# A change to a kernel

A Trainium2 kernel in raw Bass. Each change is traced through the code before it is run; then its result is given, and at the end why.

## The inputs

From the reference program:

~~~python
D_MODEL = 1024
BATCH = 1
SEQ = 1024
DEPTH = 1
D_MIX = D_MODEL
N_BRANCH = 3
LRU_HEADS = 4
LRU_BLOCK = D_MIX // LRU_HEADS
LRU_CONV_WIDTH = 4
LRU_C = 8.0
HGRN_HEADS = 8
HGRN_DK = D_MIX // HGRN_HEADS
HGRN_DV = D_MIX // HGRN_HEADS
HGRN_CHUNK = 64
GATE_CLIP = 30.0
CONF_WIDTH = 31
MEM_LEN = 256
XA_HEADS = 4
XA_HEAD_DIM = D_MODEL // XA_HEADS
D_FF = 4 * D_MODEL
EPS = 1e-6
IN_SPLIT_SIZES = (D_MIX, D_MIX,
                  D_MIX, D_MIX, D_MIX, D_MIX,
                  D_MIX, D_MIX,
                  N_BRANCH * D_MODEL)
N_IN = sum(IN_SPLIT_SIZES)
kernel_name = "hybrid_rglru_hgrn2_conformer_block"
~~~

The reference program's inputs, by name, type and shape:

~~~text
x: float32 [1, 1024, 1024]
mem: float32 [1, 256, 1024]
hgrn_lower_bounds: float32 [1, 1024]
norm_pre_mix: float32 [1, 1024]
norm_post_mix: float32 [1, 1024]
w_in: float32 [1, 1024, 11264]
lru_conv_w: float32 [1, 4, 1024]
lru_conv_b: float32 [1, 1024]
lru_wx: float32 [1, 4, 256, 256]
lru_bx: float32 [1, 1024]
lru_wa: float32 [1, 4, 256, 256]
lru_ba: float32 [1, 1024]
lru_lambda: float32 [1, 1024]
hgrn_norm_g: float32 [1, 128]
conf_dw_w: float32 [1, 31, 1024]
conf_dw_b: float32 [1, 1024]
conf_ln_g: float32 [1, 1024]
conf_ln_b: float32 [1, 1024]
w_branch: float32 [1, 3, 1024, 1024]
w_mix_out: float32 [1, 1024, 1024]
norm_pre_xa: float32 [1, 1024]
norm_post_xa: float32 [1, 1024]
mem_norm_g: float32 [1, 1024]
xa_wq: float32 [1, 1024, 1024]
xa_wkv: float32 [1, 1024, 2048]
xa_wo: float32 [1, 1024, 1024]
norm_pre_mlp: float32 [1, 1024]
norm_post_mlp: float32 [1, 1024]
mlp_w1: float32 [1, 1024, 4096]
mlp_w2: float32 [1, 4096, 1024]
~~~

## The kernel

This version passes the check below. Parts that the changes do not touch are left out, as marked.

~~~python
from contextlib import ExitStack
import concourse.bass as bass
from concourse import mybir
F32 = mybir.dt.float32
F32R = mybir.dt.float32r
U8 = mybir.dt.uint8
ACT = mybir.ActivationFunctionType
ALU = mybir.AluOpType
AX_X = mybir.AxisListType.X
P = 128
D = 1024
T = 1024
M = 256
KB = D // P
# ... lines 15 to 26 left out
XA_SCALE = float(D // XA_HEADS) ** -0.5
# ... lines 28 to 40 left out
N_GATE = N_HG + 4 * KB
N_BR = N_GATE + 3 * KB
N_MIX = N_BR + 2 * 3 * KB
# ... lines 44 to 47 left out
W_BR = N_BR
# ... lines 49 to 53 left out
BR_ORDER = ((0, 0), (1, 0), (0, 1), (1, 1), (2, 0), (2, 1))
# ... lines 55 to 60 left out
    def at(self, ins):
        ins.then_inc(self.sem, 1)
        self.k += 1
        return self.base + self.k
# ... lines 65 to 67 left out
        self.per, self.start, self.before = per, start, self.base + self.k
    def body(self, i):
        self.base, self.k = self.before + (i - self.start) * self.per, 0
    def end(self, n):
        assert self.k == self.per, (self.k, self.per)
        self.base, self.k = self.before + (n - self.start) * self.per, 0
def runs(eng, n, peel=1):
    yield from range(peel)
    with eng.Fori(peel, n) as i:
        yield i
def first(i):
    return type(i) is int and i == 0
def build(nc, xT, memT, wall, lru_gates, params, masks, ident_in, out):
    with ExitStack() as ctx:
        def sem(name):
            return ctx.enter_context(nc.semaphore(name))
        def sems(name, n=2):
            return [sem(f"{name}{i}") for i in range(n)]
        origin = -(-nc.sbuf_base // 64) * 64
        def at(name, offset, shape, dt=F32):
            return nc.alloc_sbuf_tensor_at(name, shape, dt, offset=origin + offset)
        ROW = T * 4
        HROW = HALF * 4
        ident = at("ident", 0, [P, P])
        ones = at("ones", 512, [P, P])
        par = at("par", 1472, [P, KB, NP])
        der = at("der", 1472 + 4 * KB * NP, [P, 16, KB])
        small = at("small", 1472 + 4 * KB * NP + 512, [P, 16])
        WGT = 1472 + 4 * KB * NP + 512 + 64
        w_raw = at("w_raw", WGT, [P, 2, KB, P])
        w_hi = at("w_hi", WGT + 2 * ROW, [P, 2, KB, P], F32R)
        w_lo = at("w_lo", WGT + 4 * ROW, [P, 2, KB, P], F32R)
        w_kv = at("w_kv", WGT + 2 * ROW, [P, 4, KB, P])
        KV_SLOT = (0, 2, 1, 3)
        M0 = N_CONF // 2
        HT = WGT + 6 * ROW
        h_hi = at("h_hi", HT, [P, KB, T], F32R)
        h_lo = at("h_lo", HT + KB * ROW, [P, KB, T], F32R)
        xsq = at("xsq", HT + 14 * ROW, [P, 2, T])
        CONV = HT + 16 * ROW
        PAD = CW - 1
        UB = (T + PAD + 2) * 4
        ub = [at(f"ub{p}", CONV + p * UB, [P, T + PAD]) for p in range(2)]
        sigb = at("sigb", CONV + 2 * UB, [P, T])
        cout = at("cout", CONV + 2 * UB + 3 * ROW, [P, T])
        gbuf = at("gbuf", CONV + 2 * UB + 4 * ROW, [P, T])
        lvmask = at("lvmask", CONV + 2 * UB + 3 * ROW, [P, LEVELS, HALF], U8)
        cmu = at("cmu", CONV + 2 * UB + 5 * ROW, [P, T])
        crs = at("crs", CONV + 2 * UB + 6 * ROW, [P, T])
        ARENA = CONV + 2 * UB + 7 * ROW
        kv_sb = [at(f"kv{i}", CONV + 2 * i * ROW, s, F32R) for i, s in
                 enumerate(([P, KB, M], [P, KB, M], [P, MT, D], [P, MT, D]))]
# ... lines 120 to 125 stand in the diff
        x_sb = at("x_sb", ARENA, [P, KB, T])
        mem = at("mem", ARENA + 8 * ROW, [P, KB, M])
        mem_g = at("mem_g", ARENA + 10 * ROW, [P, KB, M])
        k_t = at("k_t", ARENA + 12 * ROW, [P, 2, M])
        m_rt = at("m_rt", ARENA + 12 * ROW + 2 * M * 4, [P, MT])
        m_id = at("m_id", ARENA + 13 * ROW, [P, MT, P])
        mem_sq = at("mem_sq", ARENA + 14 * ROW, [P, KB, M])
        x_acc = at("x_acc", ARENA + 16 * ROW, [P, T])
        x_r = at("x_r", ARENA + 17 * ROW, [P, T])
        m_acc = at("m_acc", ARENA + 18 * ROW, [P, M])
        m_r = at("m_r", ARENA + 18 * ROW + 1024, [P, M])
        ht = at("ht", ARENA + 14 * ROW, [P, 2, T])
        LXB = (T + 2 * LW) * 4
        lxb = [at(f"lxb{p}", ARENA + p * LXB, [P, T + LW - 1]) for p in range(2)]
        L = ARENA + 2 * LXB
        lxc = at("lxc", L, [P, 2, T])
        lxc_hi = at("lxc_hi", L + 2 * ROW, [P, 2, T], F32R)
        lxc_lo = at("lxc_lo", L + 4 * ROW, [P, 2, T], F32R)
        ltanh = at("ltanh", L + 2 * ROW, [P, 2, T])
        ldec = at("ldec", L + 4 * ROW, [P, 2, T])
        lg_raw = at("lg_raw", L + 6 * ROW, [P, 2, 2, 2 * P])
        lg_hi = at("lg_hi", L + 7 * ROW, [P, 2, 2, 2 * P], F32R)
        lg_lo = at("lg_lo", L + 8 * ROW, [P, 2, 2, 2 * P], F32R)
        lgx = at("lgx", L + 9 * ROW, [P, 2, T])
        lga = at("lga", L + 11 * ROW, [P, 2, T])
        lsq = at("lsq", L + 13 * ROW, [P, 2, T])
        lgel = at("lgel", L + 15 * ROW, [P, 2, T])
        TOP = L + 17 * ROW
        assert origin + TOP <= nc.sbuf_usable_end, (origin + TOP, nc.sbuf_usable_end)
        names = ("zc", "sp", "sn", "f", "b", "k", "q", "qp2", "kp", "kp2", "vt", "vtok", "gg", "attn",
                 "kr", "krt", "qpf", "state", "osq")
        hg = {}
        for i, name in enumerate(names):
            hg[name] = at(f"hg_{name}", ARENA + i * ROW, [P, T])
        hqp = [at(f"hg_qp{i}", ARENA + (7, 19)[i // 2] * ROW + i % 2 * HROW, [P, HALF]) for i in range(4)]
        hkp = [at(f"hg_kp{i}", ARENA + (8 + i // 2) * ROW + i % 2 * HROW, [P, HALF]) for i in range(3)]
        hg["qs"] = at("hg_qs", CONV, [P, T])
        hg["nw"] = at("hg_nw", CONV + 2 * UB + 6 * ROW, [P, T])
        assert ROW <= UB
        hg["oc"] = at("hg_oc", CONV + 2 * UB + ROW, [P, T])
        hg["rt"] = at("hg_rt", CONV + 2 * UB + 2 * ROW, [P, T])
        yb_hi = [at(f"yb_hi{s}", ARENA + s * 8 * ROW, [P, KB, HALF], F32R) for s in range(2)]
        yb_lo = [at(f"yb_lo{s}", ARENA + s * 8 * ROW + 4 * ROW, [P, KB, HALF], F32R) for s in range(2)]
        yst = [at(f"yst{i}", ARENA + (16 + i) * ROW, [P, 2, HALF]) for i in range(2)]
        nt = [at(f"nt{i}", ARENA + (17 - i) * ROW, [P, 2, HALF]) for i in range(2)]
        xs_mix = at("xs_mix", ARENA + 8 * ROW, [P, 4, 2, HALF])
        xs_xa = at("xs_xa", HT + 12 * ROW, [P, 4, 2, HALF])
        xs_end = at("xs_end", HT, [P, 4, 2, HALF])
        xs_of = (xs_mix, xs_mix, xs_xa, xs_xa, xs_xa, xs_end)
# ... lines 175 to 177 left out
        hx_hi = [at(f"hx_hi{h}", HT + h * 8 * ROW, [P, KB, HALF], F32R) for h in range(2)]
        hx_lo = [at(f"hx_lo{h}", HT + h * 8 * ROW + 4 * ROW, [P, KB, HALF], F32R) for h in range(2)]
        kh, kl = (at(f"k_{s}", HT + 2 * i * ROW, [P, KB, M], F32R) for i, s in enumerate(("hi", "lo")))
        vh, vl = (at(f"v_{s}", HT + (4 + 2 * i) * ROW, [P, MT, D], F32R) for i, s in enumerate(("hi", "lo")))
# ... lines 182 to 185 left out
        xa = ctx.enter_context(nc.psum_tensor("xa", [P, T], F32))
        xb = ctx.enter_context(nc.psum_tensor("xb", [P, T], F32))
        cacc = [xa, xb]
# ... lines 189 to 195 left out
        stat = [xa[:, h * HALF:(h + 1) * HALF] for h in range(2)]
# ... lines 197 to 202 left out
        conv_d = dram("conv_d", [KB, P, T])
# ... lines 204 to 206 left out
        x_d = dram("x_d", [D, T])
        branch_d = (lru_d, hgrn_d, conv_d)
        def half_pair(d, t, h):
            return d[bass.ds(t, 2), :, h * HALF:(h + 1) * HALF].rearrange("t p n -> p t n")
# ... lines 211 to 224 left out
        mm_done = sem("mm_done")
        evac = sems("evac")
        dve_step, act_step = sem("dve_step"), sem("act_step")
# ... lines 228 to 234 left out
        conv_done, conv_stored, glu_stored, glu_loaded = sem("conv_done"), sem("conv_stored"), sem("glu_stored"), sems("glu_loaded")
# ... lines 236 to 245 left out
        gate_stored = sems("gate_stored")
        csum_ready, cmean_mm, cmean_ready, cdev_ready, cdev_sq, cvar_ready, cvar_mm, cstd_ready = (
            sem(s) for s in ("csum_ready", "cmean_mm", "cmean_ready", "cdev_ready", "cdev_sq",
                             "cvar_ready", "cvar_mm", "cstd_ready"))
        cdev_loaded, y_loaded = sems("cdev_loaded", KB // 2), sems("y_loaded")
# ... lines 251 to 271 left out
        def _(pe):
# ... lines 273 to 295 left out
            def half_pair(m, r, hi, lo, between=None):
                for u in range(2):
                    if u and between:
                        between()
                    pe.wait_ge(w_split, 2 * (m - M0) + u + 1)
                    pe.wait_ge(evac[u], max(m - 1, N_BR // 2) if type(m) is int else m - 1)
                    product(u, half_bank(u, r), hi, lo).then_inc(mm_done, 1)
            def half_tiles(m0, hi, lo):
                with pe.Fori(m0 // 2, m0 // 2 + 2) as i:
                    for r in range(2):
                        half_pair(2 * i + r, r, hi, lo)
# ... lines 307 to 330 left out
            nc.tensor.matmul(xa[:, 0:M], ones[:], m_acc[:], start=True, stop=True).then_inc(mem_stat, 1)
# ... lines 332 to 354 left out
            with pe.Fori(0, KB // 2) as b:
# ... lines 356 to 362 left out
                for p in range(2):
                    for g, acc in enumerate((xa, xb)):
# ... lines 365 to 392 left out
            def keys_turn(h):
                pe.wait_ge(kr_ready, h)
                pe.wait_ge(vtok_done, h)
                in_order(NCH - 1, lambda slot, ch: nc.tensor.transpose(xa[:, slot], hg["kr"][:, ch], ident[:])).then_inc(ktr_done, 1)
            def chunk_states(h):
                pe.wait_ge(krt_done, h)
                in_order(NCH - 1, lambda slot, ch: nc.tensor.matmul(
                    xa[:, slot], hg["krt"][:, slot], hg["vtok"][:, ch], start=True, stop=True)).then_inc(ds_done, 1)
# ... lines 401 to 410 left out
            def head_stat(h):
                pe.wait_ge(osq_done, h)
                for n in range(2):
                    cols = slice(n * HALF, (n + 1) * HALF)
                    mm = nc.tensor.matmul(xa[:, cols], ones[:], hg["osq"][:, cols], start=True, stop=True)
# ... lines 416 to 427 left out
                half_of(1, 0)
                head_output(h)
                half_of(1, 1).then_inc(mm_done, 1)
                head_stat(h)
            for h in runs(pe, KB):
                m = N_HG // 2 + 2 * h
                if first(h):
                    full_tile(m, 0)
                    full_tile(m, 1)
                else:
                    tiles_beside_tail(m, h)
                take(m + 1, 0)
                half_of(0, 0)
                if first(h):
                    half_of(0, 1).then_inc(mm_done, 1)
                pe.wait_ge(evac[1], m + 1)
                if not first(h):
                    pe.wait_ge(oc_done, h)
                per_chunk(NCH, lambda c, ch: nc.tensor.matmul(
                    xb[:, ch], hg["k"][:, ch], hg["q"][:, ch], start=True, stop=True)).then_inc(diag_done, 1)
                if first(h):
                    take(m + 1, 1)
                    quarter_of(1, 0, 0)
                    level(h, 1)
                else:
                    half_of(0, 1).then_inc(mm_done, 1)
                    level(h, 1)
                    take(m + 1, 1)
                    quarter_of(1, 0, 0)
                level(h, 2)
                quarter_of(1, 0, 1)
                level(h, 3)
                quarter_of(1, 1, 0)
                level(h, 4)
                quarter_of(1, 1, 1).then_inc(mm_done, 1)
                level(h, 5)
                pe.wait_ge(evac[0], m + 2)
                if not first(h):
                    pe.wait_ge(hy_ready, h)
                per_chunk(NCH, lambda c, ch: nc.tensor.transpose(xa[:, ch], hg["vt"][:, ch], ident[:])).then_inc(vtr_done, 1)
            tiles_beside_tail(N_GATE // 2, KB)
            with pe.Fori(N_GATE // 2 + 1, N_BR // 2) as m:
                full_tile(m, 0)
                full_tile(m, 1)
            def all_tokens_sum(acc, ready, count, done):
                pe.wait_ge(ready, count)
                for n in range(2):
                    cols = slice(n * HALF, (n + 1) * HALF)
                    mm = nc.tensor.matmul(xa[:, cols], ones[:], acc[:, cols], start=True, stop=True)
# ... lines 477 to 490 stand in the diff
                pe.wait_ge(nacc_ready[h], q)
                if c < 4:
                    nc.tensor.matmul(stat[h], ones[:], nacc[h][:], start=True, stop=True).then_inc(nstat_done[h], 1)
                    return
                nc.tensor.matmul(stat[h], ones[:], nacc[h][:], start=True, stop=False)
                pe.wait_ge(ysq_done, KB * (h + 1))
                nc.tensor.matmul(stat[h], ones[:], sqm[:, 1], start=False, stop=True).then_inc(nstat_done[h], 1)
            def pre_stat(c):
                h, q = c % 2, 2 * (c // 2) + 2
                pe.wait_ge(nacc_ready[h], q)
                nc.tensor.matmul(stat[h], ones[:], nacc[h][:], start=True, stop=True).then_inc(nstat_done[h], 1)
            def half_stage(n0, hi, lo, c=None):
                m = n0 // 2
                half_pair(m, 0, hi, lo, (lambda: post_stat(c)) if c is not None else None)
                for j in range(1, 4):
                    half_pair(m + j, j % 2, hi, lo)
                if c is not None and c < 3:
                    pre_stat(c)
            pe.wait_ge(mg_split, 8)
            half_stage(N_MIX, hx_hi[0], hx_lo[0])
            pe.wait_ge(mg_split, 16)
            half_stage(N_MIX + KB, hx_hi[1], hx_lo[1], 0)
            pe.wait_ge(hx_split, 4)
            half_stage(N_Q, hx_hi[0], hx_lo[0], 1)
            pe.wait_ge(hx_split, 8)
            def scores(i):
                h, hd = divmod(i, XA_HEADS)
                for st in range(ST):
                    c = i * ST + st
                    if c >= ST:
                        pe.wait_ge(exp_done, c - ST + 1)
                    rows = slice(st * P, (st + 1) * P)
                    for k in range(2):
                        t = 2 * hd + k
                        mm = mm3(score_bank(st), yb_hi[h][:, t, rows], yb_lo[h][:, t, rows], kh[:, t], kl[:, t], k == 0, k == 1)
                    mm.then_inc(sc_done, 1)
            def probs_turn(i):
                pe.wait_ge(p_ready, ST * (i + 1))
                for mt in range(MT):
                    for st in range(ST):
                        at0 = mt * HALF + st * P
                        mm = nc.tensor.transpose(xa[:, at0:at0 + P], prob[i % 2][:, st, mt * P:(mt + 1) * P], ident[:])
                mm.then_inc(tr_done, 1)
            def values(i):
                pe.wait_ge(pt_split, i + 1)
                if i == 0:
                    pe.wait_ge(v_loaded, 32)
                    for u in range(2):
                        pe.wait_ge(evac[u], N_WO // 2)
# ... lines 540 to 555 left out
            for j in range(3):
                half_pair((N_Q + KB) // 2 + j, j % 2, hx_hi[1], hx_lo[1])
            half_pair(N_WO // 2 - 1, 1, hx_hi[1], hx_lo[1], first_scores)
# ... lines 559 to 566 left out
            half_pair(N_WO // 2, 0, yb_hi[0], yb_lo[0], last_but_one)
            values(7)
            pe.wait_ge(o_split, 14)
            for j in range(1, 4):
                half_pair(N_WO // 2 + j, j % 2, yb_hi[0], yb_lo[0])
            pe.wait_ge(o_split, 16)
            half_stage(N_WO + KB, yb_hi[1], yb_lo[1], 2)
            for h in range(2):
                n0 = N_MLP + h * 2 * FFB * KB
                pe.wait_ge(hx_split, 8 + 4 * (h + 1))
                for kind, b in MLP_ORDER:
                    if kind == "up" and b == 0:
                        half_stage(n0, yb_hi[h], yb_lo[h], 3 + h)
                    elif kind == "up":
                        half_tiles(n0 // 2, yb_hi[h], yb_lo[h])
# ... lines 582 to 589 left out
        def _(dve):
            v = nc.vector
            s = Steps(dve, dve_step)
            def done(ins):
                s.wait(s.at(ins))
# ... lines 595 to 598 left out
            def newton(y, t, total, scale):
                done(v.scalar_tensor_tensor(t, total, EPS / scale, t, ALU.add, ALU.mult))
                return v.scalar_tensor_tensor(y, t, 1.5, y, ALU.subtract, ALU.mult)
# ... lines 602 to 626 left out
            done(newton(m_r[:], m_acc[:], xa[:, 0:M], 1.0 / D))
# ... lines 628 to 685 left out
            done(newton(x_r[:], x_acc[:], xb[:], 1.0 / D))
# ... lines 687 to 701 left out
            def conv_taps(src, c, taps, base):
                for j in taps:
                    w = pc(c, CONF_W + j)
                    acc = cacc[j % 2][:]
                    if j == CW - 1:
                        s.wait(base + j - 1)
                        ins = v.scalar_tensor_tensor(cout[:], src[:, j:j + T], w, acc, ALU.mult, ALU.add)
# ... lines 709 to 717 left out
            def cout_free(q, stored):
                if stored:
                    dve.wait_ge(conv_stored, 16 * q)
            def conv_end(q, stored, last, even=cout, odd=cacc[1]):
                s.wait(last)
                add(cout[:], even[:], odd[:]).then_inc(conv_done, 1)
# ... lines 724 to 726 left out
                add(cmu[:], cmu[:], cout[:]).then_inc(csum_ready, 1)
# ... lines 728 to 826 left out
            def states(h):
                dve.wait_ge(ylru_stored, 16 * KB // 2)
                dve.wait_ge(ds_done, h)
                done(v.tensor_copy(hg["state"][:, 0:CHUNK], xa[:, 0:CHUNK]))
                for c in range(1, NCH - 1):
                    ch = slice(c * CHUNK, (c + 1) * CHUNK)
                    end = TIME_ORDER[c] * CHUNK + (CHUNK - 1 if c < NCH // 2 else 0)
                    ins = v.scalar_tensor_tensor(hg["state"][:, ch], hg["state"][:, (c - 1) * CHUNK:c * CHUNK],
                                                 f[:, end:end + 1], xa[:, ch], ALU.mult, ALU.add)
# ... lines 836 to 842 left out
            def normed_output(h, gated):
                dve.wait_ge(hrt_done, h)
                done(newton(hg["rt"][:], hg["nw"][:], xa[:], 1.0 / P))
# ... lines 846 to 902 left out
            with dve.Fori(1, KB) as h:
                s.body(h)
                head(h)
            s.end(KB)
            scores_out(KB - 1, LEVELS)
            states(KB)
            normed_output(KB, gated_output(KB, N_GATE // 2))
            dve.wait_ge(glu_loaded[0], 16)
            cout_free(KB // 2 - 1, True)
            last = conv_taps(ub[1], KB - 2, range(CW), s.base + s.k)
            conv_end(KB // 2 - 1, True, last)
            def centred(p):
                idx, j = divmod(p, 4)
                h = BR_ORDER[idx][1]
                cols = slice(h * HALF, (h + 1) * HALF)
                dve.wait_ge(cdev_ready, KB)
                dve.wait_ge(y_split, p - 1)
                for u in range(2):
                    mul(yst[p % 2][:, u], cdev[:, 2 * j + u, cols], crs[:, cols]).then_inc(y_pre, 1)
            def split_branch(p):
                idx, j = divmod(p, 4)
                dve.wait_ge(y_hi_done, p + 1)
                low(yb_lo[idx % 2][:, 2 * j:2 * j + 2], yst[p % 2][:], yb_hi[idx % 2][:, 2 * j:2 * j + 2]).then_inc(y_split, 1)
            v.memset(ub[0][:, 0:PAD], 0.0)
            done(v.memset(crs[:], 0.0))
            for i in range(KB // 2):
                dve.wait_ge(glu_loaded[1 - i % 2], 16 * ((i + 1) // 2) + 16)
                cout_free(i + KB // 2, True)
                base = s.base + s.k
                if i < KB // 2 - 1:
                    last = conv_taps(ub[i % 2], 2 * i + 1, range(CW), base)
                else:
                    conv_taps(ub[i % 2], 2 * i + 1, range(9), base)
                    split_branch(i - 1)
                    conv_taps(ub[i % 2], 2 * i + 1, range(9, 25), base)
                    split_branch(i)
                    last = conv_taps(ub[i % 2], 2 * i + 1, range(25, CW), base)
                conv_end(i + KB // 2, True, last)
                if 0 < i < KB // 2 - 1:
                    split_branch(i - 1)
            def mixed_low(q):
                h, j = BR_ORDER[q // 4][1], q % 4
                for u in range(2):
                    t = 2 * j + u
                    dve.wait_ge(mg_hi_done, KB * h + t + 1)
                    low(hx_lo[h][:, t], macc[h][:, t], hx_hi[h][:, t]).then_inc(mg_split, 1)
            def deviations(j):
                dve.wait_ge(cdev_loaded[j], 16)
                for u in range(2):
# ... lines 952 to 958 stand in the diff
                    add(crs[:], crs[:], buf[:]).then_inc(cvar_ready, 1)
            for q in range(24):
                idx, j = divmod(q, 4)
                br, h = BR_ORDER[idx]
                m = N_BR // 2 + q
                slot = gst[q % 2]
                if q < 20:
                    if BR_ORDER[idx + 1][0] == 2:
                        centred(q + 4)
                    split_branch(q + 4)
                dve.wait_ge(g_loaded[q % 2], 16 * (q // 2) + 16)
                for u in range(2):
                    dve.wait_ge(mm_done, 2 * m + u + 1)
                    out_ = slot[:, u] if br else macc[h][:, 2 * j + u]
                    mul(out_, half_bank(u, q % 2), slot[:, u]).then_inc(evac[u], 1)
                if br:
                    if br == 2:
                        dve.wait_ge(g_used, sums_to(4 * BR_ORDER.index((1, h)) + j))
                    for u in range(2):
# ... lines 978 to 994 stand in the diff
                for u in range(2):
                    t = 2 * j + u
                    if t == 0:
                        continue
                    dve.wait_ge(sq_done, KB * c + t + 1)
                    if t > 1:
                        dve.wait_ge(sum_used, 6 * c + t - 1)
                    if t < KB - 1:
                        add(sums[h], sums[h], sqm[:, u]).then_inc(sum_used, 1)
                    else:
                        add(nacc[h][:], sums[h], sqm[:, u]).then_inc(nacc_ready[h], 1)
            def root(c, q):
                h = c % 2
                dve.wait_ge(nrt_done[h], q)
                done(newton(rn[h][:], nacc[h][:], stat[h], 1.0 / D))
            def residual(c, j):
                h = c % 2
                pair = xx[h][:, 2 * j:2 * j + 2]
                if c < 4:
                    if j == 0:
                        for u in range(2):
                            dve.wait_ge(evac[u], (N_MIX, N_MIX + KB, N_WO, N_WO + KB)[c] // 2 + 4)
                    both = rn[h][:].rearrange("p (o n) -> p o n", o=1).to_broadcast([P, 2, HALF])
                    last = s.at(mul(pair, pair, both))
                else:
                    for u in range(2):
                        t = 2 * j + u
                        last = s.at(scaled(xx[h][:, t], xx[h][:, t], par[:, t, G_POST_MLP:G_POST_MLP + 1], rn[h][:]))
                s.wait(last)
                dve.wait_ge(xs_loaded[j], 16 * (c + 1))
                sub(pair, xs_of[c][:, j], pair).then_inc(x_new, 1)
            def pre_low(c, j):
                h, gain = c % 2, (G_PRE_XA, G_PRE_MLP)[c // 2]
                hi, lo = ((hx_hi, hx_lo), (yb_hi, yb_lo))[c // 2]
                for u in range(2):
                    t = 2 * j + u
                    dve.wait_ge(hn_hi_done, KB * c + t + 1)
                    ins = v.scalar_tensor_tensor(lo[h][:, t], xx[h][:, t], par[:, t, gain:gain + 1], hi[h][:, t].bitcast(F32),
                                                 ALU.mult, ALU.subtract)
                ins.then_inc(hx_split, 1)
            def pre_sums(c, j):
                h = c % 2
                sq = nt[j % 2]
                dve.wait_ge(xnsq_done, 4 * c + j + 1)
                if j == 0:
                    ins = add(sums[h], sq[:, 0], sq[:, 1])
                else:
                    dve.wait_ge(xn_used, 3 * c + j)
                    done(add(sums[h], sums[h], sq[:, 0]))
# ... lines 1044 to 1069 left out
            def query_out(h, t):
                dve.wait_ge(q_hi_done, KB * h + t + 1)
                low(yb_lo[h][:, t], half_bank(t % 2, t // 2 % 2), yb_hi[h][:, t]).then_inc(evac[t % 2], 1)
# ... lines 1073 to 1110 left out
            def value_low(i, dt):
                h, hd = divmod(i, XA_HEADS)
                dve.wait_ge(o_hi_done, 2 * i + dt + 1)
                low(yb_lo[h][:, 2 * hd + dt], value_bank(i, dt), yb_hi[h][:, 2 * hd + dt]).then_inc(o_split, 1)
# ... lines 1115 to 1117 left out
            for i in range(2 * XA_HEADS):
                more = i + 2 < 2 * XA_HEADS
                dve.wait_ge(pt_hi_done, i + 1)
                low(pt_lo[:], xa[:].rearrange("p (m n) -> p m n", m=MT), pt_hi[:]).then_inc(pt_split, 1)
# ... lines 1122 to 1207 left out
        def _(act):
            a = nc.scalar
            s = Steps(act, act_step)
            def done(ins):
                s.wait(s.at(ins))
            def copy(out, x, scale=1.0):
                return a.activation(out, x, ACT.Copy, scale=scale)
            def rsqrt(y, t, x, scale):
                done(a.activation(y, x, ACT.Abs_reciprocal_sqrt, bias=eps, scale=scale))
                return a.activation(t, y, ACT.Square, scale=(scale / 2) ** 0.5)
# ... lines 1218 to 1221 left out
            rsqrt(m_r[:], m_acc[:], xa[:, 0:M], 1.0 / D).then_inc(mem_rt, 1)
# ... lines 1223 to 1239 left out
            rsqrt(x_r[:], x_acc[:], xb[:], 1.0 / D).then_inc(x_rt, 1)
# ... lines 1241 to 1260 left out
            for b in runs(act, KB // 2):
# ... lines 1262 to 1274 left out
                for p in range(2):
                    for g, (out_, acc, bias) in enumerate(((lgx, xa, LRU_BX), (lga, xb, LRU_BA))):
# ... lines 1277 to 1288 left out
            def state_keys(h):
                act.wait_ge(ktr_done, h)
                last = (NCH - 1) * CHUNK
                copy(hg["krt"][:, 0:last], xa[:, 0:last]).then_inc(krt_done, 1)
# ... lines 1293 to 1301 left out
            def output_norm(h):
                act.wait_ge(hstat_done, h)
                rsqrt(hg["rt"][:], hg["nw"][:], xa[:], 1.0 / P).then_inc(hrt_done, 1)
            def head(h):
# ... lines 1306 to 1320 left out
                ins.then_inc(evac[0], 1)
                act.wait_ge(lv_ready, LEVELS * h + 1)
                act.wait_ge(mm_done, 2 * m + 4)
                a.activation(hg["sp"][:], ps[1][:], ACT.Sigmoid).then_inc(hsigg, 1)
                act.wait_ge(vtr_done, h + 1)
                copy(hg["vtok"][:], xa[:]).then_inc(vtok_done, 1)
            act.wait_ge(glu_stored, 16 * (KB // 2 + 1))
            head(0)
            s.loop(1, start=1)
            with act.Fori(1, KB) as h:
                s.body(h)
                head(h)
            s.end(KB)
            state_keys(KB)
            def branch_high(p):
                idx, j = divmod(p, 4)
                y = yst[p % 2]
                if BR_ORDER[idx][0] == 2:
                    for u in range(2):
                        act.wait_ge(y_pre, KB * BR_ORDER[idx][1] + 2 * j + u + 1)
                        c = 2 * j + u
                        last = s.at(a.activation(y[:, u], y[:, u], ACT.Silu, bias=pc(c, CONF_LB), scale=pc(c, CONF_G)))
                    s.wait(last)
                else:
                    act.wait_ge(y_loaded[p % 2], 16 * (p // 2 + 1))
                copy(yb_hi[idx % 2][:, 2 * j:2 * j + 2], y[:]).then_inc(y_hi_done, 1)
            for i in range(4):
                for r in range(3):
                    for u, buf in enumerate((sigb, gbuf)):
                        m = N_GATE // 2 + 3 * i + r
                        if r or not first(i):
                            act.wait_ge(gate_stored[u], 48 * i + 16 * r)
                        act.wait_ge(mm_done, 2 * m + u + 1)
                        a.activation(buf[:], ps[u][:], ACT.Sigmoid).then_inc(evac[u], 1)
                        if first(i) and r == 0:
                            (output, output_norm)[u](KB)
                    if r == 1:
                        branch_high(i)
            def mixed_high(q):
                h, j = BR_ORDER[q // 4][1], q % 4
                for u in range(2):
                    t = 2 * j + u
                    act.wait_ge(g_used, sums_to(q - 1) + u + 1)
                    copy(hx_hi[h][:, t], macc[h][:, t]).then_inc(mg_hi_done, 1)
            for q in range(24):
                idx, j = divmod(q, 4)
                if idx and j == 0:
                    act.wait_ge(mm_done, N_BR + KB * idx)
                if q < 20:
                    branch_high(q + 4)
# ... lines 1371 to 1390 stand in the diff
                m = (N_MIX, N_MIX + KB, N_WO, N_WO + KB)[c] // 2 + j
                if j == 0 and c < 2:
                    act.wait_ge(mg_split, KB * (c + 1))
                elif j == 0:
                    act.wait_ge(hx_split, 4 * (c - 1))
                    act.wait_ge(nacc_ready[h], 2)
                    act.wait_ge(x_stored, 16 * 8)
                for u in range(2):
                    t = 2 * j + u
                    act.wait_ge(mm_done, 2 * m + u + 1)
                    if t > 2:
                        act.wait_ge(sum_used, 6 * c + t - 2)
                    elif t and c:
                        act.wait_ge(nacc_ready[1 - h], 2 * ((c - 1) // 2) + 1)
                    a.activation(sqm[:, u] if t else sums[h], half_bank(u, j % 2), ACT.Square).then_inc(sq_done, 1)
                    a.activation(xx[h][:, t], half_bank(u, j % 2), ACT.Identity, scale=par[:, t, gain:gain + 1]).then_inc(evac[u], 1)
            def norm_root(c, q):
                h = c % 2
                act.wait_ge(nstat_done[h], q)
                rsqrt(rn[h][:], nacc[h][:], stat[h], 1.0 / D).then_inc(nrt_done[h], 1)
            def load_residual(c, j):
                act.dma_start(xs_of[c][:, j], rows_pair(xT if c < 2 else x_d, j, c % 2)).then_inc(xs_loaded[j], 16)
            def new_x(c, j):
                h = c % 2
                act.wait_ge(x_new, 4 * c + j + 1)
                pair = xx[h][:, 2 * j:2 * j + 2]
                if c >= 4:
                    act.dma_start(rows_pair(out, j, h), pair).then_inc(out_stored, 16)
                    return
                act.dma_start(rows_pair(x_d, j, h), pair).then_inc(x_stored, 16)
                if c % 2 == 0:
                    load_residual(c + 1, j)
                gain, hi = (G_PRE_XA, G_PRE_MLP)[c // 2], (hx_hi, yb_hi)[c // 2][h]
                for u in range(2):
                    t = 2 * j + u
                    a.activation(hi[:, t], xx[h][:, t], ACT.Identity, scale=par[:, t, gain:gain + 1]).then_inc(hn_hi_done, 1)
                if j > 1:
                    act.wait_ge(xn_used, 3 * c + j - 1)
                elif c:
                    act.wait_ge(nacc_ready[1 - h], 2 * ((c - 1) // 2) + 2)
                a.activation(nt[j % 2][:], pair, ACT.Square).then_inc(xnsq_done, 1)
            def chain(c, pair):
                q = 2 * (c // 2) + 1
                norm_root(c, q)
                pair(0)
                new_x(c, 0)
                new_x(c, 1)
                if c % 2:
                    pair(1)
                new_x(c, 2)
# ... lines 1441 to 1457 left out
            def query_high(h, t):
                act.wait_ge(mm_done, N_Q + KB * h + t + 1)
                copy(yb_hi[h][:, t], half_bank(t % 2, t // 2 % 2)).then_inc(q_hi_done, 1)
# ... lines 1461 to 1490 left out
            for i in range(2 * XA_HEADS):
# ... lines 1492 to 1495 left out
                copy(pt_hi[:], xa[:].rearrange("p (m n) -> p m n", m=MT)).then_inc(pt_hi_done, 1)
                if i + 2 < 2 * XA_HEADS:
                    exponentials(i + 2)
                for dt in range(2):
                    act.wait_ge(pv_done, 2 * i + dt + 1)
                    copy(yb_hi[h][:, 2 * hd + dt], value_bank(i, dt)).then_inc(o_hi_done, 1)
# ... lines 1502 to 1561 left out
        def _(sp):
            def weights(m, u, shift=0):
                if type(m) is not int or m > M0:
                    sp.wait_ge(w_split, 2 * (m - M0) + u - 1)
                sp.dma_start(w_raw[:, u], wall[bass.ds(2 * m + u - shift, 1)].rearrange("o p n -> p (o n)")).then_inc(w_loaded[u], 16)
            def weight_tiles(n0, n1, shift=0):
                with sp.Fori(n0 // 2, n1 // 2) as m:
                    for u in range(2):
                        weights(m, u, shift)
            def weights_of(m, q):
                weights(m + q // 2, q % 2)
# ... lines 1573 to 1591 left out
            def conf_store(i):
# ... lines 1593 to 1595 left out
                sp.dma_start(one(conv_d, 2 * i - 2), cout[:]).then_inc(conv_stored, 16)
# ... lines 1597 to 1633 left out
            for h in runs(sp, KB):
                m = N_HG // 2 + 2 * h
                for q in range(4):
                    weights_of(m, q)
                if first(h):
                    lru_store(KB // 2)
                    sp.wait_ge(conv_stored, 16 * (KB // 2 - 1))
                    sp.dma_start(lvmask[:].rearrange("p l n -> p (l n)").bitcast(F32), masks).then_inc(mask_in, 16)
                    sp.wait_ge(glu_stored, 16 * (KB // 2 + 1))
                    sp.dma_start(ub[1][:, PAD:], one(glu_d, KB // 2)).then_inc(glu_loaded[0], 16)
                else:
                    hgrn_store(h)
                    sp.sem_inc(hy_free, 1)
            def gate_store(m):
                for u, buf in enumerate((sigb, gbuf)):
                    sp.wait_ge(evac[u], m)
                    sp.dma_start(one(gate_d, 2 * m - 2 + u - N_GATE), buf[:]).then_inc(gate_stored[u], 16)
            def load_branch(p):
                idx, j = divmod(p, 4)
                if p >= 2:
                    sp.wait_ge(y_split, p - 1)
                sp.dma_start(yst[p % 2][:], half_pair(branch_d[BR_ORDER[idx][0]], 2 * j, BR_ORDER[idx][1])).then_inc(y_loaded[p % 2], 16)
            def odd_conv_store(i):
                sp.wait_ge(conv_done, KB // 2 + i)
                sp.dma_start(one(conv_d, 2 * i - 1), cout[:]).then_inc(conv_stored, 16)
            def load_glu(i):
                sp.dma_start(ub[i % 2][:, PAD:], one(glu_d, i)).then_inc(glu_loaded[1 - i % 2], 16)
            sp.wait_ge(evac[1], N_GATE // 2 - 1)
            load_glu(0)
            for g in range(12):
                m = N_GATE // 2 + g
                for u in range(2):
                    weights(m, u)
                if g:
                    gate_store(m)
                if g == 2:
                    hgrn_store(KB)
                    load_branch(0)
                    load_branch(1)
                if g == 4:
                    sp.wait_ge(conv_done, KB // 2)
                    sp.dma_start(one(conv_d, KB - 2), cout[:]).then_inc(conv_stored, 16)
                    load_glu(1)
                if g in (6, 8, 10):
                    i = g // 2 - 2
                    odd_conv_store(i)
                    if i > 1:
                        load_branch(i)
                    if i < 3:
                        load_glu(i + 1)
            for q in range(24):
                idx, j = divmod(q, 4)
# ... lines 1686 to 1693 stand in the diff
                elif q > 1:
                    if BR_ORDER[(q - 2) // 4][0]:
                        sp.wait_ge(g_used, sums_to(q - 2))
                    else:
# ... lines 1698 to 1709 stand in the diff
                    load_branch(q + 5)
            shift = 24
            for n in (N_MIX, N_MIX + KB, N_Q):
                shift += KB if n == N_MIX + KB else 0
                weight_tiles(n, n + KB, shift)
            shift += KB
            kv_in = ((kh, k_loaded), (kl, k_loaded), (vh, v_loaded), (vl, v_loaded))
            for t in range(KB):
                weights((N_Q + KB) // 2 + t // 2, t % 2, shift)
                if t == KB // 2:
                    sp.wait_ge(mm_done, N_Q + KB)
                if t >= KB // 2:
                    q = t - KB // 2
                    buf, loaded = kv_in[q]
                    sp.dma_start(buf[:].bitcast(F32).rearrange("p a b -> p (a b)"), kv_d[q]).then_inc(loaded, 16)
            weight_tiles(N_WO, N_WO + KB, shift)
            weight_tiles(N_WO + KB, N_MLP, shift + KB)
            shift += KB
            weight_tiles(N_MLP, N_MLP + 2 * FFB * KB, shift)
            weight_tiles(N_MLP + 2 * FFB * KB, N_END, shift + 2 * FFB * KB)
            sp.wait_ge(out_stored, 16 * 8)
def kernel(x, mem, hgrn_lower_bounds, norm_pre_mix, norm_post_mix, w_in, lru_conv_w, lru_conv_b, lru_wx, lru_bx,
           lru_wa, lru_ba, lru_lambda, hgrn_norm_g, conf_dw_w, conf_dw_b, conf_ln_g, conf_ln_b, w_branch, w_mix_out,
           norm_pre_xa, norm_post_xa, mem_norm_g, xa_wq, xa_wkv, xa_wo, norm_pre_mlp, norm_post_mlp, mlp_w1, mlp_w2):
    import numpy as np
    import concourse.bacc as bacc
    from concourse.bass_utils import run_bass_kernel_spmd
    f32 = np.float32
    def tiles(w):
        w = np.asarray(w, f32)
        return w.reshape(KB, P, -1, P).transpose(2, 1, 0, 3).reshape(-1, P, KB * P)
    win = tiles(np.asarray(w_in)[0]).reshape(-1, KB, P, KB * P)
    lx, ly, hq, hf, hi, hgate, ca, cg = (win[i] for i in range(8))
    wk, wv = np.asarray(xa_wkv)[0][:, :D], np.asarray(xa_wkv)[0][:, D:]
    wv = np.asarray(wv, f32).reshape(KB // 2, 2, P, 2, HALF).transpose(3, 0, 2, 1, 4).reshape(KB, P, KB * P)
    wall = [tiles(wk), wv]
    for c in range(KB):
        wall += [cg[c:c + 1], ca[c:c + 1]]
    for b in range(KB // 2):
        wall += [lx[2 * b:2 * b + 2], ly[2 * b:2 * b + 2]]
    for h in range(KB):
        wall += [w[h:h + 1] for w in (hf, hq, hi, hgate)]
    wall += [win[8 + i] for i in range(3)]
    wall += [tiles(np.asarray(w_branch)[0, i]) for i in range(3)]
    wall += [tiles(np.asarray(w)[0]) for w in (w_mix_out, xa_wq, xa_wo)]
    w1, w2 = np.asarray(mlp_w1)[0], np.asarray(mlp_w2)[0]
    for kind, b in MLP_ORDER:
        block = slice(b * D, (b + 1) * D)
        wall.append(tiles(w1[:, block] if kind == "up" else w2[block]))
# ... lines 1759 to 1781 left out
    out = nc.dram_tensor("out", [D, T], F32, kind="ExternalOutput").ap()
# ... lines 1783 to 1785 left out
~~~

## The check

Each version is built for the chip and then run in the instruction-level simulator with its race detector on. The run must end, and the outputs must be finite and agree with the reference within bounds. A version can fail by a data race, a semaphore race, a deadlock, NaN or inf, wrong values, a read of memory that it has not written, or a refusal by the build. The simulator fills memory that was never written with NaN and refuses most reads of bytes that still belong to an earlier tile.

## Change 1, to the kernel above

~~~diff
--- before.py
+++ after.py
@@ -120,6 +120,8 @@
         macc = [at(f"macc{h}", CONV + h * 4 * ROW, [P, KB, HALF]) for h in range(2)]
         gst = [at(f"gst{i}", ARENA + (18 + i) * ROW, [P, 2, HALF]) for i in range(2)]
         cdev = at("cdev", HT + 8 * ROW, [P, KB, T])
+        csq = [at(f"csq{i}", HT + i * ROW, [P, T]) for i in range(2)]
+        crt = at("crt", HT + 2 * ROW, [P, T])
         assert 5 * ROW <= 2 * UB + 3 * ROW
         xx = [at(f"xx{h}", CONV + h * 4 * ROW, [P, KB, HALF]) for h in range(2)]
         sqm = at("sqm", ARENA - ROW, [P, 2, HALF])
@@ -477,14 +479,14 @@
                 mm.then_inc(done, 1)
             for i in range(6):
                 pe.wait_ge(y_split, 4 * (i + 1))
-                if i > 1:
+                if i not in (0, 2):
                     half_tiles((N_BR + KB * i) // 2, yb_hi[i % 2], yb_lo[i % 2])
                     continue
                 for j in range(4):
-                    half_pair(N_BR // 2 + 4 * i + j, j % 2, yb_hi[i], yb_lo[i])
+                    half_pair(N_BR // 2 + 4 * i + j, j % 2, yb_hi[i % 2], yb_lo[i % 2])
                     if i == 0 and j == 0:
                         all_tokens_sum(cmu, csum_ready, KB, cmean_mm)
-                    if i == 1 and j == 2:
+                    if i == 2 and j == 1:
                         all_tokens_sum(crs, cvar_ready, KB, cvar_mm)
             def post_stat(c):
                 h, q = c % 2, 2 * (c // 2) + 1
@@ -952,7 +954,7 @@
                     t = 2 * j + u
                     sub(cdev[:, t], cmu[:], cdev[:, t]).then_inc(cdev_ready, 1)
             def variance(j):
-                for u, buf in enumerate((cout, gbuf)):
+                for u, buf in enumerate(csq):
                     dve.wait_ge(cdev_sq, 2 * j + u + 1)
                     if j or u:
                         dve.wait_ge(cvar_ready, 2 * j + u)
@@ -978,17 +980,17 @@
                         dve.wait_ge(evac[u], m + 1)
                         t = 2 * j + u
                         add(macc[h][:, t], macc[h][:, t], slot[:, u]).then_inc(g_used, 1)
-                if 0 < q < 5:
+                if q in (1, 3, 5, 7):
                     if q == 1:
                         dve.wait_ge(cmean_ready, 1)
-                    deviations(q - 1)
-                if 1 < q < 6:
-                    variance(q - 2)
+                    deviations(q // 2)
+                if q in (2, 4, 6, 8):
+                    variance(q // 2 - 1)
                 if q and BR_ORDER[(q - 1) // 4][0] == 2:
                     mixed_low(q - 1)
-                if q == 7:
+                if q == 10:
                     dve.wait_ge(cstd_ready, 1)
-                    done(newton(crs[:], cout[:], xa[:], 1.0 / D))
+                    done(newton(crs[:], crt[:], xa[:], 1.0 / D))
             mixed_low(23)
             def post_sums(c, j):
                 h = c % 2
@@ -1371,20 +1373,18 @@
                 if q == 0:
                     act.wait_ge(cmean_mm, 1)
                     copy(cmu[:], xa[:], 1.0 / D).then_inc(cmean_ready, 1)
-                if 0 < q < 5:
-                    for u, buf in enumerate((cout, gbuf)):
-                        t = 2 * q - 2 + u
+                if q in (1, 3, 5, 7):
+                    for u, buf in enumerate(csq):
+                        t = q - 1 + u
                         act.wait_ge(cdev_ready, t + 1)
-                        if q == 1:
-                            act.wait_ge((conv_stored, gate_stored[1])[u], (16 * KB, 16 * 3 * KB // 2)[u])
-                        else:
+                        if q > 1:
                             act.wait_ge(cvar_ready, t - 1)
                         a.activation(buf[:], cdev[:, t], ACT.Square).then_inc(cdev_sq, 1)
                 if q and BR_ORDER[(q - 1) // 4][0] == 2:
                     mixed_high(q - 1)
-                if q == 7:
+                if q == 10:
                     act.wait_ge(cvar_mm, 1)
-                    rsqrt(crs[:], cout[:], xa[:], 1.0 / D).then_inc(cstd_ready, 1)
+                    rsqrt(crs[:], crt[:], xa[:], 1.0 / D).then_inc(cstd_ready, 1)
             mixed_high(23)
             def post_evict(c, j):
                 h, gain = c % 2, (G_POST_MIX, G_POST_XA)[c // 2]
@@ -1686,8 +1686,10 @@
                 br, h = BR_ORDER[idx]
                 m = N_BR // 2 + q
                 for u in range(2):
-                    weights(m, u, KB * (idx - br))
+                    if q != 1 or u:
+                        weights(m, u, KB * (idx - br))
                 if q == 0:
+                    weights(m + 1, 0, KB * (idx - br))
                     gate_store(m)
                     for u in range(2):
                         sp.wait_ge(gate_stored[u], 16 * 3 * KB // 2)
@@ -1698,12 +1700,12 @@
                         for u in range(2):
                             sp.wait_ge(evac[u], m - 1)
                 sp.dma_start(gst[q % 2][:], half_pair(gate_d, KB * br + 2 * j, h)).then_inc(g_loaded[q % 2], 16)
+                if q in (1, 3, 5, 7):
+                    sp.wait_ge(conv_stored, 16 * (KB - (q == 1)))
+                    t = q - 1
+                    sp.dma_start(cdev[:, t:t + 2], conv_d[t:t + 2].rearrange("t p n -> p t n")).then_inc(cdev_loaded[q // 2], 16)
                 if q == 1:
                     odd_conv_store(KB // 2)
-                    sp.wait_ge(conv_stored, 16 * KB)
-                if 0 < q < 5:
-                    t = 2 * q - 2
-                    sp.dma_start(cdev[:, t:t + 2], conv_d[t:t + 2].rearrange("t p n -> p t n")).then_inc(cdev_loaded[q - 1], 16)
                 if q == 0:
                     load_branch(4)
                 if q + 5 < 16:
~~~

### Trace

1. Diff by hunk.
   - Buffers: `csq[0..1]` at HT+0 and HT+1 ROW, `crt` at HT+2 ROW. TOP does not grow.
   - PE: `i = 1` moves into `half_tiles`. `i = 2` is unrolled, with the variance sum after j == 1 (q = 9) instead of q = 6.
   - DVE: `variance` reads `csq`. Deviations run at q = 1,3,5,7 and variances at q = 2,4,6,8. The Newton step runs at q = 10 with `crt`.
   - ACT: squares go to `csq` at q = 1,3,5,7, the waits on `conv_stored`/`gate_stored[1]` are removed, and rsqrt runs at q = 10 into `crt`.
   - SP: the weight tile (m+1, 0) is fetched at q = 0 and skipped at q = 1.
   - SP: `cdev` loads run at q = 1,3,5,7, the first before the last `odd_conv_store`.

2. Are the indices complete?
   - SP `t = q - 1` gives 0,2,4,6, signalling `cdev_loaded[q // 2]` = 0,1,2,3.
   - DVE `deviations(q // 2)` takes 0,1,2,3.
   - ACT `t = q - 1 + u` gives 0..7.
   - DVE `variance(q // 2 - 1)` takes 0,1,2,3.
   - Each of the eight tiles is used once, and `cvar_ready` ends at 8 = KB.

3. Who else owns HT+0..3 ROW? Before this phase it is `h_hi`, read by PE for the gate tiles. SP at q = 0 runs `gate_store(m)`, which waits `evac[u]` ≥ N_BR//2, so every gate matmul has finished. The `cdev` load follows it on SP, and ACT's first square waits `cdev_ready` 1, which follows `cdev_loaded[0]`. So the first `csq` write is ordered after the last `h_hi` read. Afterwards `hx_hi[0]` takes these bytes in `mixed_high`, first at q = 17, where `BR_ORDER[4][0] == 2`. It waits `g_used`, which DVE raises after its q = 10 Newton step. `cdev` spans HT+8..16 ROW and does not meet `csq` or `crt`. Lines 175 to 177 and 182 to 185 are left out, so other names there cannot be examined.

4. Can ACT overwrite `csq[u]` too early? Tile t reuses the buffer of t-2. `act.wait_ge(cvar_ready, t - 1)` means adds 0..t-2 have completed. At t = 2 the count is 1, at t = 7 it is 6. For q = 1 both buffers are fresh. DVE waits `cdev_sq` 2j+u+1 before reading, and waits `cvar_ready` 2j+u before re-reading `crs`. No hazard.

5. The removed waits protected `cout` and `gbuf`. `macc[1]` covers CONV+4..8 ROW. UB is 4224 bytes, so 2 UB = 2 ROW + 256.
   - `cout` is at 5 ROW+256..6 ROW+256, `gbuf` at 6 ROW+256..7 ROW+256, `cmu` at 7 ROW+256..8 ROW+256, and `crs` starts past `macc[1]`.
   - `macc[1]` is first written at q = 8. Tiles 2..4 (q = 9, 10) meet `cout`, 4..6 meet `gbuf`, and 6,7 (q = 11) meet `cmu`.
   - Is the last store of `cout` complete by q = 9? SP waits `conv_stored` 128 at q = 3 before the load that signals `cdev_loaded[1]`, and DVE waits for that in `deviations(1)`. Closed.
   - The `gbuf` store is awaited by SP at q = 0 through `gate_stored[u]`, before `gst` is loaded; DVE waits `g_loaded`. Closed.
   - `cmu` is last read in `deviations(3)` at q = 7, four turns before q = 11.
   - Leaving rsqrt scratch in `cout` at q = 10 would have collided; `crt` avoids that.

6. Is the first `cdev` load safe before row 7 is stored? It reads `conv_d[0:2]`. The seven stores before it are rows 0,2,4,6 and 1,3,5, the last at g = 10. `16 * (KB - (q == 1))` = 112 needs all seven in full, since the eighth is issued only afterwards on SP. The Trainium skill's DMA page warns that two DMAs in flight on one semaphore can fill a count early; here no surplus increment exists. At q = 3, 5, 7 the count is 128, all eight stores, so rows 6 and 7 are covered at q = 7.
   Its destination is old `h_lo` space, covered by the evac wait of step 3.

7. Does `weights(m + 1, 0)` hang or overwrite? With m = N_BR//2 it waits `w_split` ≥ 2(m-M0)+1, so tile (m,0) has been split out of `w_raw[:, 0]`. The splitter is in left-out lines. For `w_hi[:, 0]` to be free, PE must have multiplied gate tile m-1. That needs `evac` of tile m-2, and ACT's gate turns need at most 48·3+16·2 = 176 = 11 stores per slot, issued at g = 1..11 before this point. The twelfth store, now behind the wait, is not among them. Remaining convolution and branch loads were also issued by g = 10.
   The order on slot 0 stays (m,0),(m+1,0),(m+2,0), and q = 0 and 1 share `idx` and `br`, so the shift is 0 for both. At q = 1 slot 1 is still loaded.

8. PE loops. For `i = 1`, `half_tiles` takes m0 = N_BR//2 + 4. The same parity requirement as `i = 3`, which differs by 8, so `2 * i + r` covers the same four tiles with r = 0,1,0,1. Its evac wait m-1 exceeds N_BR//2, so the `max` lost in the loop is irrelevant. For `i = 2`, `yb_hi[i % 2]` is slot 0, as in the old loop form, and two-element lists are not indexed by 2. Four pairs still give eight `mm_done`.

9. Deadlock around q = 9? PE waits `cvar_ready` 8 after issuing q = 9. DVE's `variance(3)` at q = 8 needs mm_done of q = 8 (already issued) and `cdev_sq` 8. That needs ACT at q = 7, hence `cdev_ready` 8 from DVE at q = 7 and `cvar_ready` 6 from DVE at q = 6. ACT at q = 8 waits `mm_done` N_BR+16, the first two branch halves, also earlier. ACT at q = 10 waits `cvar_mm`, issued before PE's q = 10. DVE at q = 10 waits `cstd_ready` after its `mm_done`. No loop.
   For q = 3: DVE's `split_branch(7)` needs ACT's `branch_high(7)`, which precedes ACT's `cdev_ready` wait. Fine.

10. `xa` and `crs`. The variance sum writes `xa` at q = 9. The earlier `xa` reader, ACT's mean copy, signals `cmean_ready`, and DVE's deviations follow it before `cvar_ready`. ACT overwrites `crs` only after `cvar_mm`, and DVE finishes with `done(newton(...))`. First use of `crs` is `centred(16)` at q = 12, two turns later. The definition of `half_bank` is left out; its visible uses pair it with the projection tiles, and the mean sum already shares this phase with `xa`. Later `xa` writers (`post_stat`) come in the mixing output, behind `mg_split`.
   `rsqrt(crs, crt, xa)` writes `crt` before Newton reads it. Squares are fp32 SBUF on ACT, adds are fp32 SBUF on DVE, both legal.

11. Weighing. No fault was met. The riskiest new access is `csq`/`crt` over `h_hi`, closed by `sp.wait_ge(evac[u], m)` ahead of the `cdev` load. Next is the dropped `conv_stored` wait, closed by SP's 128 at q = 3 and `cdev_loaded[1]`. Left-out aliases and the splitter leave a small doubt. The forecast is that the version passes.

Verdict before the run: it passes the check (chance of passing: 91 in 100).

### Result

The version passed the check. It also gave the right result on a Trainium2 chip.

## Why change 1 passed

A near version failed with a data race:

~~~text
RaceCondition: Single-core race (core 0)
WRITE(cout_64) without proper synchronization with prior op WRITE(macc1_74) which is DVE instruction #1033, but this WRITE is only synchronized with DVE instructions through #1031.
Prior Instruction I-8266 : DVE TensorTensor wait:S[mm_done]>=123 out=[dt.float32@macc1_74_set+1024:[[4096, 128], [1, 512]]] in=[dt.float32@ps0_set+512:[[1024, 128], [1, 512]], dt.float32@gst1_76_set:[[1024, 128], [1, 512]]] op=AluOpType.mult  update:S[evac0]++1
[cut]
~~~

From that version to this one:

~~~diff
--- before.py
+++ after.py
@@ -121,4 +121,6 @@
         gst = [at(f"gst{i}", ARENA + (18 + i) * ROW, [P, 2, HALF]) for i in range(2)]
         cdev = at("cdev", HT + 8 * ROW, [P, KB, T])
+        csq = [at(f"csq{i}", HT + i * ROW, [P, T]) for i in range(2)]
+        crt = at("crt", HT + 2 * ROW, [P, T])
         assert 5 * ROW <= 2 * UB + 3 * ROW
         xx = [at(f"xx{h}", CONV + h * 4 * ROW, [P, KB, HALF]) for h in range(2)]
@@ -953,5 +955,5 @@
                     sub(cdev[:, t], cmu[:], cdev[:, t]).then_inc(cdev_ready, 1)
             def variance(j):
-                for u, buf in enumerate((cout, gbuf)):
+                for u, buf in enumerate(csq):
                     dve.wait_ge(cdev_sq, 2 * j + u + 1)
                     if j or u:
@@ -989,5 +991,5 @@
                 if q == 10:
                     dve.wait_ge(cstd_ready, 1)
-                    done(newton(crs[:], cout[:], xa[:], 1.0 / D))
+                    done(newton(crs[:], crt[:], xa[:], 1.0 / D))
             mixed_low(23)
             def post_sums(c, j):
@@ -1373,10 +1375,8 @@
                     copy(cmu[:], xa[:], 1.0 / D).then_inc(cmean_ready, 1)
                 if q in (1, 3, 5, 7):
-                    for u, buf in enumerate((cout, gbuf)):
+                    for u, buf in enumerate(csq):
                         t = q - 1 + u
                         act.wait_ge(cdev_ready, t + 1)
-                        if q == 1:
-                            act.wait_ge((conv_stored, gate_stored[1])[u], (16 * KB, 16 * 3 * KB // 2)[u])
-                        else:
+                        if q > 1:
                             act.wait_ge(cvar_ready, t - 1)
                         a.activation(buf[:], cdev[:, t], ACT.Square).then_inc(cdev_sq, 1)
@@ -1385,5 +1385,5 @@
                 if q == 10:
                     act.wait_ge(cvar_mm, 1)
-                    rsqrt(crs[:], cout[:], xa[:], 1.0 / D).then_inc(cstd_ready, 1)
+                    rsqrt(crs[:], crt[:], xa[:], 1.0 / D).then_inc(cstd_ready, 1)
             mixed_high(23)
             def post_evict(c, j):
~~~

The easiest break was moving the root from q = 7 to q = 10. `macc[1]` starts at CONV+4 ROW with half-ROW tiles. `cout` covers CONV+5 ROW+256 to 6 ROW+256, so it overlaps tiles 2, 3 and 4. `BR_ORDER[2]` is `(0, 1)`, so DVE writes tiles 2 and 3 at q = 9. The line that keeps this right is `crt = at("crt", HT + 2 * ROW, [P, T])`, used by `rsqrt(crs[:], crt[:], xa[:], 1.0 / D)` and by the Newton step.

The near version kept `cout` there. Its message names the DVE product into `macc1` at element 1024 (tile 2), waiting `mm_done` 123, which is u = 0 of q = 9. The `cout` writer is not identified. It is likely ACT's Square inside `rsqrt` at q = 10. That follows `cvar_mm`, whose matmul waited only for DVE's `cvar_ready` 8 from q = 8, so nothing orders it after the product. A wait alone would still leave live sums overwritten (not run).

The passing kernel before the change was protected by order: its root ran at q = 7, where DVE waits `cstd_ready`, before the first `macc[1]` write at q = 8. The new scratch lies on `h_hi`, free once `gate_store(m)` at q = 0 has waited `evac[u]` up to N_BR//2. The rule comes from the code's offsets and the message.

The trace in hindsight. The forecast was right. Step 5 decided it: it laid `cout`, `gbuf` and `cmu` over the tiles of `macc[1]` and said that rsqrt scratch in `cout` at q = 10 "would have collided", which the near run confirms. Step 3 closed the new place through the evac wait. Step 7 rested on the left-out splitter, step 3 on unseen aliases in left-out lines, and step 10 on the left-out `half_bank`. The message shows that a product reads `ps0`, a tensor other than `xa`, so that doubt closes for the slot it names. The pass shows no clash with the aliases or the splitter in the simulator, and the chip gave the right result.

To carry over. When a statistic is delayed across loop turns, recompute in bytes which accumulator tiles alias its scratch and in which turn they are first written. Then check that the scratch's new place is free from its first write to its last read.
